# A change to a kernel

A Trainium2 kernel in raw Bass. Each change is traced through the code before it is run; then its result is given, and at the end why.

## The inputs

From the reference program:

~~~python
D_MODEL = 1024
BATCH = 1
SEQ = 512
DEPTH = 1
DEC_BATCH = 1
DEC_SEQ = 64
PAST_LEN = 512
CHUNK = 64
MIX_WIDTH = D_MODEL
R_WIDTH = MIX_WIDTH // 2
R_HEAD = 64
R_HEADS = R_WIDTH // R_HEAD
DECAY_LORA = 64
AAA_LORA = 64
GATE_LORA = 128
R_PROJ = 3 * R_WIDTH + DECAY_LORA + AAA_LORA + GATE_LORA
R_GN_EPS = R_HEAD * 1e-5
M_WIDTH = MIX_WIDTH - R_WIDTH
M_HEADDIM = 64
M_HEADS = M_WIDTH // M_HEADDIM
M_GROUPS = 2
M_STATE = 64
CONV_W = 4
CONV_DIM = M_WIDTH + 2 * M_GROUPS * M_STATE
M_PROJ = M_WIDTH + CONV_DIM + M_HEADS
IN_PROJ = R_PROJ + M_PROJ
N_KEYS = 128
N_EXPERTS = N_KEYS * N_KEYS
P_HEADS = 8
P_QDIM = 256
P_TOPK = 16
PEER_BLOCK = 256
NORM_EPS = 1e-6
kernel_name = 'hymba_rwkv7_mamba2_peer_stream_step'
~~~

The reference program's inputs, by name, type and shape:

~~~text
x_prompt: float32 [1, 512, 1024]
x_sample: float32 [1, 64, 1024]
state_rwkv_shift: float32 [1, 1, 1792]
state_rwkv_wkv: float32 [1, 1, 8, 64, 64]
state_mamba_conv: float32 [1, 1, 3, 768]
state_mamba_ssm: float32 [1, 1, 8, 64, 64]
norm1_w: float32 [1, 1024]
w_in: float32 [1, 1024, 3080]
rwkv_mu: float32 [1, 1792]
rwkv_w0: float32 [1, 512]
rwkv_w2: float32 [1, 64, 512]
rwkv_a0: float32 [1, 512]
rwkv_a2: float32 [1, 64, 512]
rwkv_g2: float32 [1, 128, 512]
rwkv_k_k: float32 [1, 512]
rwkv_k_a: float32 [1, 512]
rwkv_r_k: float32 [1, 8, 64]
rwkv_ln_w: float32 [1, 512]
rwkv_ln_b: float32 [1, 512]
mamba_conv_w: float32 [1, 4, 768]
mamba_conv_b: float32 [1, 768]
mamba_dt_bias: float32 [1, 8]
mamba_A_log: float32 [1, 8]
mamba_D: float32 [1, 8]
mamba_norm_w: float32 [1, 512]
w_out: float32 [1, 1024, 1024]
norm2_w: float32 [1, 1024]
peer_w_q: float32 [1, 1024, 2048]
peer_sub_keys: float32 [1, 2, 128, 128]
peer_u: float32 [1, 16384, 1024]
peer_v: float32 [1, 16384, 1024]
final_norm_w: float32 [1024]
~~~

## The kernel

This version passes the check below. Parts that the changes do not touch are left out, as marked.

~~~python
from collections import namedtuple
from contextlib import ExitStack
import numpy as np
import concourse.bass as bass
from concourse import mybir
F32 = mybir.dt.float32
F32R = mybir.dt.float32r
U32 = mybir.dt.uint32
ALU = mybir.AluOpType
ACT = mybir.ActivationFunctionType
AX_X = mybir.AxisListType.X
P = 128
D_MODEL = 1024
SEQ = 512
DEC_SEQ = 64
TOK = SEQ + DEC_SEQ
HALF = TOK // 2
DT = D_MODEL // P
R_WIDTH = 512
M_WIDTH = 512
HEADS = 8
HD = 64
R_PROJ = 1792
CONV_DIM = 768
CONV_W = 4
RT = R_PROJ // P
XT_ = CONV_DIM // P
ZT = M_WIDTH // P
NCT = RT + XT_ + ZT + 1
# ... lines 30 to 33 left out
NORM_EPS = 1e-6
# ... lines 35 to 41 left out
NT = len(TILES)
LEVELS = 6
HALF_T = 64
JJ = 4
# ... lines 46 to 51 stand in the diff
KEY4, KEY5 = NH * JJ, NH * JJ + AHEAD4
FETCH = 256
C_ID, C_ONE, C_TRI, C_REV, C_DINC, C_DEXC = (P * n for n in range(6))
C_MS = P * 6
# ... lines 56 to 58 left out
def shape_constants():
# ... lines 60 to 63 left out
    c[:, C_ONE:C_ONE + P] = 1
# ... lines 65 to 73 left out
    for n in range(LEVELS):
        b = 1 << n
        low = (s // (2 * b) == t // (2 * b)) & (s // b > t // b)
        c[:, C_LEV + HALF_T * n:C_LEV + HALF_T * (n + 1)] = (low | (s == t)) if n else low
        if n == 0:
            high = (s // 2 == t // 2) & (t > s)
            c[:, C_LTB:C_LTB + HALF_T] = high
# ... lines 81 to 85 left out
def three_products(pe, out, ah, al, bh, bl, first, last):
    pe.matmul(out, ah, bh, start=first, stop=False)
    pe.matmul(out, ah, bl, start=False, stop=False)
    return pe.matmul(out, al, bh, start=False, stop=last)
class Acts:
    def __init__(self, core, ctx, name, x=None):
        self.x = core.sb(name + "_x", [P, DT, TOK], ctx=ctx) if x is None else x
        self.hi = core.sb(name + "_hi", [P, DT, TOK], F32R, ctx=ctx)
        self.lo = core.sb(name + "_lo", [P, DT, TOK], F32R, ctx=ctx)
class Core:
    def __init__(self, nc, ctx, a):
        self.nc, self.ctx, self.a = nc, ctx, a
        self.psum = ctx.enter_context(nc.psum_tensor("banks", [P, 8, 512], F32))
# ... lines 99 to 104 stand in the diff
    def sb(self, name, shape, dt=F32, ctx=None):
        return (ctx or self.ctx).enter_context(self.nc.sbuf_tensor(name, shape, dt))
    def sem(self, name):
        return self.ctx.enter_context(self.nc.semaphore(name))
    def bank(self, n):
        return self.psum[:, n % 8, :]
class Chain:
    def __init__(self, sem):
        self.sem, self.n = sem, 0
    def on(self, eng):
        self.eng = eng
        return self
    def __call__(self, ins):
        ins.then_inc(self.sem, 1)
        self.n += 1
# ... lines 120 to 130 stand in the diff
        self.done = core.sem(name + "_done")
        self.taken = core.sem(name + "_taken")
    def load(self, sp, c):
        if c >= 3:
            sp.wait_ge(self.low, c - 2)
# ... lines 136 to 164 stand in the diff
        self.core, self.which, self.halves, self.b = core, which, halves, bank
        self.sq = core.sb(name + "_sq", [P, 2, TOK], ctx=ctx) if sq is None else sq
        self.ctx, self.name = ctx, name
        self.ny = 2 if halves else DT
# ... lines 169 to 175 stand in the diff
        self.root = core.sb(name + "_root", [P, TOK], ctx=ctx)
        self.inv = core.sb(name + "_inv", [P, TOK], ctx=ctx)
        self.y = core.sb(name + "_y", [P, self.ny, TOK], ctx=ctx)
    def act_squares(self, act, ready=None):
        for dt in range(DT):
            if ready is not None:
                act.wait_ge(*ready(dt))
            if dt >= 2:
                act.wait_ge(self.summed, self.b8 + dt - 1)
            act.activation(self.sq[:, dt % 2, :], self.acts.x[:, dt, :], ACT.Square).then_inc(self.squared, 1)
    def pe_sums(self, pe):
        for dt in range(DT):
            pe.wait_ge(self.squared, self.b8 + dt + 1)
            for half in range(2):
                ins = pe.matmul(self.core.psum[:, self.b + half, 0:HALF], self.core.ones[:, :],
                                self.sq[:, dt % 2, half * HALF:(half + 1) * HALF],
# ... lines 192 to 198 stand in the diff
            act.wait_ge(self.scaled, self.b9 + dt + 2)
            act.activation(self.acts.hi[:, dt, :], self.y[:, dt % 2, :], ACT.Copy).then_inc(self.high, 1)
    def dve(self, dve):
        dve.wait_ge(self.summed, self.b8 + DT)
        for half in range(2):
# ... lines 204 to 210 stand in the diff
            if dt < DT:
                if dt >= self.ny:
                    dve.wait_ge(self.low, self.b8 + dt - 1)
                dve.scalar_tensor_tensor(out=self.y[:, dt % self.ny, :], in0=self.acts.x[:, dt, :],
                                         scalar=self.core.norms[:, self.which, dt:dt + 1],
                                         in1=self.inv[:, :], op0=ALU.mult, op1=ALU.mult).then_inc(self.scaled, 1)
            if self.halves and dt:
                dve.wait_ge(self.high, self.b8 + dt)
                dve.tensor_tensor(self.acts.lo[:, dt - 1, :], self.y[:, (dt - 1) % 2, :],
                                  self.acts.hi[:, dt - 1, :].bitcast(F32), ALU.subtract).then_inc(self.low, 1)
class MixParams:
    def __init__(self, core, ctx):
        self.cst = core.sb("shape_constants", [P, C_N], ctx=ctx)
        self.rows = core.sb("param_rows", [P, 8, R_WIDTH], ctx=ctx)
        self.heads_row = core.sb("mamba_D", [P, HEADS], ctx=ctx)
        self.w2 = core.sb("w2", [P, R_WIDTH], ctx=ctx)
        self.g2 = core.sb("g2", [P, R_WIDTH], ctx=ctx)
        self.loaded = core.sem("mix_params_in")
    def load(self, sp, a):
        for dst, src in ((self.cst[:, :], a["consts"]), (self.rows[:, :, :], a["rows"]),
                         (self.heads_row[:, :], a["mamba_D"]), (self.w2[:, :], a["w2"]), (self.g2[:, :], a["g2"])):
            sp.dma_start(dst, src).then_inc(self.loaded, 16)
class TileRows:
    def __init__(self, core, ctx):
        self.pm = core.sb("pm_in", [P, 2, RT, P], ctx=ctx)
        self.xbc = core.sb("xbc_in", [P, 2, XT_, P], ctx=ctx)
        self.z = core.sb("z_in", [P, 2, ZT, P], ctx=ctx)
        self.dt = core.sb("dt_in", [8, 2, 2, P], ctx=ctx)
        self.pm_in = [core.sem(f"tile_pm_in{n}") for n in range(2)]
        self.mamba_in = [core.sem(f"tile_mamba_in{n}") for n in range(2)]
# ... lines 241 to 247 left out
    def load_z(self, sp, a, i):
        tok, T, rc, xc = TILES[i]
        sp.dma_start(self.z[:, i % 2, :, 0:T], a["z"][:, :, tok:tok + T]).then_inc(self.mamba_in[i % 2], 16)
def project_in(core, following, tiles):
# ... lines 252 to 259 stand in the diff
        tmp = core.sb("tmp1", [P, 2, XWIN], ctx=ctx)
        par = core.sb("par1", [P, 3 * RT + XT_ * (CONV_W + 1 + CONV_W - 1)], ctx=ctx)
        mu, shift_in, = par[:, 0:RT], par[:, RT:2 * RT]
        cw = par[:, 3 * RT:3 * RT + XT_ * CONV_W].rearrange("p (x k) -> p x k", k=CONV_W)
        cb = par[:, 3 * RT + XT_ * CONV_W:3 * RT + XT_ * (CONV_W + 1)]
        cst = par[:, 3 * RT + XT_ * (CONV_W + 1):].rearrange("p (x k) -> p x k", k=CONV_W - 1)
        shift_out = core.sb("shift_out", [P, RT, 2], ctx=ctx)
        conv_out = core.sb("conv_out", [P, XT_, 2, CONV_W - 1], ctx=ctx)
# ... lines 268 to 274 stand in the diff
        mixed = core.sem("row_mixed")
        conved = core.sem("row_conved")
        tails = core.sem("tails_copied")
        silued = core.sem("row_silued")
        dtc = core.sem("dt_act")
        dtv = core.sem("dt_dve")
        stored = core.sem("tails_stored")
        sent = [core.sem(f"row_sent{n}") for n in range(3)]
# ... lines 283 to 294 stand in the diff
                sp.dma_start(dtp[:, 0:2], a["dtp"]).then_inc(par_in, 16)
                gemm.load(sp, 3)
                for c in range(NCT - 1):
                    if c + 4 < NCT:
                        gemm.load(sp, c + 4)
                    if c == 2:
                        following.load(sp, a)
# ... lines 302 to 307 left out
                    else:
                        sp.wait_ge(gemm.taken, c + 2)
# ... lines 310 to 314 left out
                    if c in (RT // 2 + 3, RT + 3):
                        for n in range(c - 6, c - 3):
                            sp.wait_ge(sent[n % 3], 16 * (n // 3 + 1))
                        tiles.load_pm(sp, a, 0, slice(c - 3 - RT // 2, c - 3))
# ... lines 319 to 324 left out
                    if c == NCT - 3:
                        for n in range(RT + XT_ - 3, RT + XT_):
                            sp.wait_ge(sent[n % 3], 16 * (n // 3 + 1))
                        tiles.load_xbc_dt(sp, a, 0)
                for n in range(3):
# ... lines 330 to 335 stand in the diff
                    gemm.split_low(pool, c)
# ... lines 337 to 355 stand in the diff
                link(act.activation(dtp[:, 2:3], dtp[:, 1:2], ACT.Exp))
                def silu(x):
                    act.wait_ge(conved, x + 1)
                    row_free(RT + x)
                    act.activation(out[:, (RT + x) % 3, :], tmp[:, 1, :], ACT.Silu, bias=cb[:, x:x + 1]).then_inc(silued, 1)
                for c in range(-1, NCT - 1):
                    act.wait_ge(gemm.done, c + 2)
                    a0, a1 = gemm.out(c + 1, 0), gemm.out(c + 1, 1)
                    n1 = SEQ - HALF
                    if c < 0:
                        act.activation(dts[:, 0, 0:HALF], a0[0:8, :], ACT.Identity, bias=dtp[:, 0:1]).then_inc(dtc, 1)
# ... lines 367 to 373 stand in the diff
                    elif c < RT:
                        if c >= 2:
                            act.wait_ge(mixed, c - 1)
                        row = pr[:, c % 2, :]
                        act.activation(row[:, SEQ + 1:SEQ + 2], shift_in[:, c:c + 1], ACT.Copy)
                        act.activation(row[:, 1:1 + HALF], a0, ACT.Copy)
                        act.activation(row[:, 1 + HALF:1 + SEQ], a1[:, 0:n1], ACT.Copy)
                        act.activation(row[:, SEQ + 2:], a1[:, n1:], ACT.Copy).then_inc(gemm.taken, 1)
                    elif c < RT + XT_:
# ... lines 383 to 387 left out
                        act.activation(row[:, g + SEQ:g + SEQ + g], cst[:, x, :], ACT.Copy)
                        act.activation(row[:, g:g + HALF], a0, ACT.Copy)
                        act.activation(row[:, g + HALF:g + SEQ], a1[:, 0:n1], ACT.Copy)
                        act.activation(row[:, g + SEQ + g:], a1[:, n1:], ACT.Copy).then_inc(gemm.taken, 1)
                        if x >= 1:
                            silu(x - 1)
                    else:
                        if c == RT + XT_:
                            silu(XT_ - 1)
# ... lines 397 to 411 stand in the diff
                        link(dve.tensor_scalar(dts[:, 0, :], dts[:, 0, :], 0.0, None, ALU.max))
                        link(dve.tensor_tensor(dto[:, 0, :], dts[:, 0, :], dts[:, 1, :], ALU.add))
                        dve.tensor_scalar(dto[:, 1, :], dto[:, 0, :], dtp[:, 2:3], -1.0, ALU.mult, ALU.mult).then_inc(dtv, 1)
                    dve.wait_ge(gemm.taken, c + 2)
                    row = pr[:, c % 2, :]
                    link(dve.tensor_tensor(tmp[:, 0, 0:RWIN], row[:, 0:RWIN], row[:, 1:], ALU.subtract))
# ... lines 418 to 423 left out
                for x in range(XT_):
                    c = RT + x
                    dve.wait_ge(gemm.taken, c + 2)
# ... lines 427 to 480 left out
class Banks:
    def __init__(self, core, jobs):
        self.core = core
        self.done = core.sem("banks_done")
        self.taken = {"act": core.sem("banks_taken_act"), "dve": core.sem("banks_taken_dve")}
        self.number, self.order, count = {}, [], {"act": 0, "dve": 0}
        for n, (name, i, taker) in enumerate(jobs):
            count[taker] += 1
            self.number[name, i] = n
            self.order.append((self.taken[taker], count[taker]))
    def start(self, pe, name, i):
        n = self.number[name, i]
        if n >= 8:
            pe.wait_ge(*self.order[n - 8])
        return self.core.bank(n)
    def finish(self, ins):
        ins.then_inc(self.done, 1)
    def get(self, eng, name, i):
        n = self.number[name, i]
        eng.wait_ge(self.done, n + 1)
        return self.core.bank(n)
    def took(self, ins, name, i):
        ins.then_inc(self.order[self.number[name, i]][0], 1)
    def wait_taken(self, eng, name, i):
        eng.wait_ge(*self.order[self.number[name, i]])
def mix(core, params, rows_of_tile, om):
    nc, a = core.nc, core.a
    with ExitStack() as ctx:
        def sb(name, *shape, dt=F32):
            return core.sb(name, list(shape), dt, ctx)
# ... lines 511 to 523 left out
        mT, inv = m_inv[:, :, 0], m_inv[:, :, 1:3]
# ... lines 525 to 553 left out
        zeroed = core.sem("states_zeroed")
# ... lines 555 to 614 left out
        with nc.Block() as block:
            @block.sync
            def _(sp):
                def load(i):
                    for n in range(2):
                        rows_of_tile.load_pm(sp, a, i, slice(n * RT // 2, (n + 1) * RT // 2))
                    rows_of_tile.load_xbc_dt(sp, a, i)
                    rows_of_tile.load_z(sp, a, i)
# ... lines 623 to 636 left out
            def _(pe):
# ... lines 638 to 652 left out
                def a1(i, tok, T, rc, xc):
# ... lines 654 to 666 left out
                    if i == 0:
                        pe.wait_ge(zeroed, 4)
# ... lines 669 to 729 left out
                def b1(i, tok, T, rc, xc):
# ... lines 731 to 740 left out
                    if T == P:
                        lo, hi = slice(0, HALF_T), slice(HALF_T, P)
# ... lines 743 to 795 left out
                def join(i, tok, T, rc, xc):
                    lo, hi = slice(0, HALF_T), slice(HALF_T, P)
# ... lines 798 to 809 left out
                def b5(i, tok, T, rc, xc):
# ... lines 811 to 813 left out
                    cols = [slice(h * HD, (h + 1) * HD) for h in range(HEADS)]
# ... lines 815 to 872 left out
            def _(act):
# ... lines 874 to 896 left out
                def a2(i, tok, T, rc, xc):
                    o = b.get(act, "cinc", i)
                    o3 = o[0:T, :].rearrange("p (h d) -> p h d", d=HD)
                    act.activation(eneg[0:T], o3, ACT.Exp, scale=-1.0).then_inc(exps, 1)
# ... lines 901 to 908 left out
                    act.activation(small[0:T, 1, :], small[0:T, 0, :], ACT.Sqrt).then_inc(knorm, 1)
# ... lines 910 to 932 left out
                def join(i, tok, T, rc, xc):
                    lo, hi = slice(0, HALF_T), slice(HALF_T, P)
# ... lines 935 to 938 left out
                def level(n):
                    def run(i, tok, T, rc, xc):
# ... lines 941 to 945 left out
                        if n == 4:
                            act.wait_ge(mnorm_in, i + 1)
                            act.activation(msmall[0:T, 3, 0:2], msmall[0:T, 2, 0:2], ACT.Sqrt).then_inc(mnorm, 1)
# ... lines 949 to 956 left out
                def c2(i, tok, T, rc, xc):
                    act.wait_ge(gnorm_in, i + 1)
                    act.activation(small_b[0:T, 5, :], small_b[0:T, 4, :], ACT.Sqrt).then_inc(gnorm, 1)
# ... lines 960 to 964 left out
            def _(pool):
                pool.memset(st[:, 0, :, :], 0.0).then_inc(zeroed, 1)
                pool.memset(ht[:, 0, :, :], 0.0).then_inc(zeroed, 1)
                pool.memset(s0d[:], 0.0).then_inc(zeroed, 1)
                pool.memset(xt[:], 0.0).then_inc(zeroed, 1)
# ... lines 970 to 1023 left out
            def _(dve):
                link = core.chains["dve"].on(dve)
                dve.wait_ge(par_in, 5 * 16)
                dve.wait_ge(zeroed, 4)
# ... lines 1028 to 1097 left out
                def b1(i, tok, T, rc, xc):
# ... lines 1099 to 1103 left out
                    for e in range(2):
                        in_blocks(f"m{e}", i, T, inv[0:T, e, 0], C_LEV)
                    for e in range(2):
                        o = b.get(dve, f"ab{e}", i)[0:T, 0:4 * HALF_T].rearrange("p (q t) -> p q t", t=HALF_T)
                        TT(mT[0:T, e], o, block_mask(C_MSB, T), ALU.mult).then_inc(first_masked, 1)
                        b.took(TT(inv[0:T, e, 1], o, block_mask(C_LTB, T), ALU.mult), f"ab{e}", i)
# ... lines 1110 to 1121 left out
                def level(n):
                    def run(i, tok, T, rc, xc):
                        for e in range(2):
                            in_blocks(f"q{n}{e}", i, T, pq[0:T, e], C_LEV + n * HALF_T)
                        if n == 4:
# ... lines 1127 to 1129 left out
                            TS(msmall[0:T, 2, 0:2], msmall[0:T, 1, 0:2], 1.0 / 256, NORM_EPS, ALU.mult,
                               ALU.add).then_inc(mnorm_in, 1)
                        if n == 5:
                            dve.wait_ge(mnorm, i + 1)
                            dve.reciprocal(msmall[0:T, 1, 0:2], msmall[0:T, 3, 0:2]).then_inc(yinv, 1)
# ... lines 1135 to 1149 left out
                def b5(i, tok, T, rc, xc):
                    o = b.get(dve, "s", i)[:, 0:4 * HD]
                    dve.wait_ge(s0d_rdy, 2 * (i + 1))
                    for e in range(2):
                        es = slice(e * HD, (e + 1) * HD)
# ... lines 1155 to 1158 left out
                def c1(i, tok, T, rc, xc):
# ... lines 1160 to 1164 left out
                    link(TT(os_[0:T], os_[0:T], per_head(small_b[0:T, 1, :], T), ALU.subtract))
# ... lines 1166 to 1168 left out
                def c3(i, tok, T, rc, xc):
                    dve.wait_ge(gnorm, i + 1)
                    dve.reciprocal(small_b[0:T, 6, :], small_b[0:T, 5, :]).then_inc(ginv, 1)
                    if i == NT - 1:
                        scale_outputs(dve, link, i, T)
                run_parts({"A1": a1, "A2": a2, "A2b": a2b, "A3": a3, "A4": a4, "A5": a5, "Y1": y1, "Y2": y2, "Y3": y3, "B1": b1, "S1": s1, "S2": s2, "B5": b5, "C1": c1, "C3": c3,
                           **{f"L{n}": level(n) for n in range(1, LEVELS)}})
def project_out(core, acts, norm, following):
    nc, a = core.nc, core.a
# ... lines 1178 to 1184 stand in the diff
            def _(sp):
                gemm.load(sp, 0)
                gemm.load(sp, 1)
# ... lines 1188 to 1194 stand in the diff
                    following.load(sp, c)
            @block.gpsimd
            def _(pool):
                for c in range(DT):
# ... lines 1199 to 1202 left out
            def _(pe):
                for c in range(DT):
                    gemm.multiply(pe, c, ready=(low, 0) if c == 0 else None)
                norm.pe_sums(pe)
            @block.scalar
            def _(act):
                for dt in range(DT):
                    if dt == 2:
                        gemm.split_high(act, 0)
                    act.activation(acts.hi[:, dt, :], om[:, dt, :], ACT.Copy).then_inc(high, 1)
                for c in range(1, DT):
                    gemm.split_high(act, c)
                for c in range(2):
                    following.split_high(act, c)
                norm.act_squares(act, ready=lambda dt: (gemm.taken, dt + 1))
            @block.vector
            def _(dve):
                for dt in range(DT):
                    dve.wait_ge(high, dt + 1)
# ... lines 1222 to 1228 stand in the diff
                        ins = dve.tensor_tensor(x, gemm.out(c, half), x, ALU.add)
                        ins.then_inc((added, gemm.taken)[half], 1)
                dve.wait_ge(gemm.taken, DT)
def route_jobs(nq):
    jobs, h = [], 0
    for c in range(nq):
        for _ in range(4 if c == 4 else 2 if c > 4 else 0):
# ... lines 1236 to 1239 left out
def route(core, norm, gemm, jobs, sel, numbers, keys, gelu, gelu_sent, sel_out):
    nc, a = core.nc, core.a
    with ExitStack() as ctx:
        def sb(name, *shape, dt=F32):
            return core.sb(name, list(shape), dt, ctx)
        NC = 2 * P_HEADS
        job_of_q = {n: j for j, (kind, n) in enumerate(jobs) if kind == "q"}
# ... lines 1247 to 1267 left out
        ranked, zeroed = core.sem("ranked"), core.sem("scores_zeroed")
# ... lines 1269 to 1272 left out
        def sp_route(sp, spread):
# ... lines 1274 to 1276 left out
            def send(j):
                kind, n = jobs[j]
                if kind == "hidden":
                    sp.wait_ge(gemm.taken, j + 1)
                    sp.dma_start(a["hidden"][n], gelu[:, n % 2, :]).then_inc(gelu_sent[n % 2], 16)
            LAG = 4
            for j in range(len(jobs)):
                if j >= 3:
                    gemm.load(sp, j)
# ... lines 1286 to 1289 left out
        def pool_route(pool, spread):
            pool.memset(sc[:, :, NT - 1, :], 0.0).then_inc(zeroed, 1)
# ... lines 1292 to 1300 left out
        def pe_route(pe, spread):
            def scores(c):
                pe.wait_ge(gemm.taken, job_of_q[c] + 1)
                if c >= 2:
                    pe.wait_ge(s_taken, c - 1)
                for n, (tok, T, _, _) in enumerate(TILES):
                    bank = core.bank(4 + 2 * (c % 2) + n // 4)
# ... lines 1308 to 1327 left out
        def act_route(act, spread):
            def take_scores(c):
                act.wait_ge(s_done, c + 1)
                act.wait_ge(zeroed, 1)
                if c >= 2:
                    act.wait_ge(ranked, c - 1)
                bank = core.bank(4 + 2 * (c % 2))
                act.activation(sc[:, c % 2, 0:4, :], bank.rearrange("p (n k) -> p n k", n=4), ACT.Copy)
                bank = core.bank(5 + 2 * (c % 2))
                act.activation(sc[0:DEC_SEQ, c % 2, 4, :], bank[0:DEC_SEQ, 0:P], ACT.Copy).then_inc(s_taken, 1)
# ... lines 1338 to 1340 left out
            def take_picks():
                for n, (tok, T, _, _) in enumerate(TILES):
                    act.wait_ge(turned, n + 1)
                    act.activation(sel[:, :, tok:tok + T],
                                   core.psum[:, 4 + n % 4, 0:3 * P].rearrange("p (k t) -> p k t", k=3)[:, :, 0:T],
                                   ACT.Copy).then_inc(sel_out, 1)
            norm.act_root(act)
            norm.act_high(act)
            for j, (kind, n) in enumerate(jobs):
# ... lines 1350 to 1355 left out
                act.wait_ge(gemm.done, j + 1)
                if kind == "q":
# ... lines 1358 to 1360 left out
                    act.activation(qT[:, n % 2, HALF:], gemm.out(j, 1), ACT.Copy).then_inc(gemm.taken, 1)
                else:
# ... lines 1363 to 1365 left out
                    act.activation(gelu[:, n % 2, HALF:], gemm.out(j, 1), ACT.Gelu).then_inc(gemm.taken, 1)
# ... lines 1367 to 1370 left out
        def dve_route(dve, spread):
# ... lines 1372 to 1404 left out
            for h in range(P_HEADS):
# ... lines 1406 to 1424 left out
                dve.tensor_tensor(tv[:, h % 2], tv[:, h % 2], gsum[:, :, 1:2].broadcast_to([P, NT, TOPK]),
                                  ALU.subtract).then_inc(e_in, 1)
# ... lines 1427 to 1431 left out
class U:
    def __init__(self, core, ctx):
        self.dram = core.a["u"]
        self.raw = core.sb("u_raw", [P, 2, 2, DT * P], ctx=ctx)
        self.hi = core.sb("u_high", [P, 2, DT * P], F32R, ctx=ctx)
        self.lo = core.sb("u_low", [P, 2, DT * P], F32R, ctx=ctx)
        self.loaded = [core.sem(f"u_in{n}") for n in range(2)]
        self.high, self.low = core.sem("u_high_done"), core.sem("u_low_done")
    def load(self, sp, g, s):
        sp.dma_start(self.raw[:, s], self.dram[bass.ds(g * JJ + 2 * s, 2)].rearrange(
            "c p n -> p c n")).then_inc(self.loaded[s], 16)
    def split_high(self, act, g, jj):
        act.wait_ge(self.loaded[jj // 2], g * 16 + 16)
        act.activation(self.hi[:, jj % 2], self.raw[:, jj // 2, jj % 2], ACT.Copy).then_inc(self.high, 1)
    def split_low(self, pool, g, jj):
        pool.wait_ge(self.high, g * JJ + jj + 1)
        pool.tensor_tensor(self.lo[:, jj % 2], self.raw[:, jj // 2, jj % 2], self.hi[:, jj % 2].bitcast(F32),
                           ALU.subtract).then_inc(self.low, 1)
def spread_gates(core, acts, u, sel, iota, gelu, gelu_sent_ahead, sel_out, gemm):
    nc, a = core.nc, core.a
    with ExitStack() as ctx:
# ... lines 1453 to 1468 left out
        TAKE = {4: (0, 0), 8: (0, 1), 12: (1, 0), 15: (1, 1)}
        SPLIT = {2: (1, 0), 9: (0, 1)}
        DTS = 4 * DT // PER
# ... lines 1472 to 1480 left out
        def first_load(sp):
            for s in range(2):
                sp.dma_start(u.raw[:, s, 0], a["u"][KEY5 + s]).then_inc(u_in[s], 16)
        def sp_spread(sp):
# ... lines 1485 to 1497 left out
            def load_first_keys():
                sp.wait_ge(u_low, 2 * steps + 1)
                sp.dma_start(u.raw[:, 0, 0], a["u"][0]).then_inc(u_in[0], 16)
                sp.dma_start(u.raw[:, 0, 1], a["u"][1]).then_inc(u.loaded[0], 16)
# ... lines 1502 to 1515 left out
        def low(pool, it, s):
            pool.wait_ge(u_high, it * 2 + s + 1)
            pool.tensor_tensor(ul[:, s], u.raw[:, s, 0], uh[:, s].bitcast(F32), ALU.subtract).then_inc(u_low, 1)
# ... lines 1519 to 1521 left out
        def pool_spread(pool):
# ... lines 1523 to 1526 left out
            pool.sem_inc(u.low, 1)
            u.split_low(pool, 0, 1)
        def pe_spread(pe):
            pe.sem_inc(hid_done, 4)
            pe.wait_ge(sel_out, NT)
            with pe.Fori(0, steps) as it:
                for g in range(PER):
                    s, half, dt0 = g * DTS // (2 * DT), g * DTS // DT % 2, g * DTS % DT
                    if dt0 == 0:
                        pe.wait_ge(u_low, it * 2 + s + 1 + 2)
                        pe.wait_ge(gelu_done, it * 4 + 2 * s + half + 1)
                    cols = slice(half * HALF, (half + 1) * HALF)
# ... lines 1539 to 1544 left out
                    if g == 0:
                        pe.wait_ge(gemm.taken, gemm.count)
# ... lines 1547 to 1553 left out
        def split(act, it, s):
            act.wait_ge(u_in[s], 16 * it + 16)
            act.wait_ge(hid_done, it * 4 + 2 * s + 2)
            act.activation(uh[:, s], u.raw[:, s, 0], ACT.Copy).then_inc(u_high, 1)
# ... lines 1558 to 1563 left out
        def first_high(act):
            act.wait_ge(u_in[0], 16)
            act.activation(uh[:, 0], u.raw[:, 0, 0], ACT.Copy).then_inc(u_high, 1)
# ... lines 1567 to 1575 left out
        def act_spread(act):
            def step(it, last):
                for g in range(PER):
# ... lines 1579 to 1587 left out
                    act.activation(stage[:, b, :, r * FOUR:(r + 1) * FOUR, :], src, ACT.Copy).then_inc(staged, 1)
                    if g in TAKE:
                        s, half = TAKE[g]
                        act.wait_ge(hid_done, it * 4 + 2 * s + half + 1 + 4)
# ... lines 1592 to 1603 left out
            act.sem_inc(u.high, 1)
# ... lines 1605 to 1651 left out
def experts(core, acts, u, route, spread, following):
    nc, a = core.nc, core.a
    with ExitStack() as ctx:
        def sb(name, *shape, dt=F32):
            return core.sb(name, list(shape), dt, ctx)
        OUTS = 2 * DT
        QW = D_MODEL // 4
        wh, wl = sb("w_high", P, 2, JJ, TOK, dt=F32R), sb("w_low", P, 2, JJ, TOK, dt=F32R)
# ... lines 1660 to 1676 left out
        def groups(whole, loaded, before=None, after=None, align=None):
# ... lines 1678 to 1700 left out
        def sp_whole(sp, g, par, first, last):
            for s in range(2):
                if not first:
                    sp.wait_ge(u.low, (g - 1) * JJ + 2 * s + 2)
# ... lines 1705 to 1725 left out
        def split_v_high(act, g, q):
            act.wait_ge(v_in[q], g * 16 + 16)
            act.wait_ge(out_done, g * OUTS + 4 * q + 4 + OUTS)
            act.activation(vh[:, q], v_raw[:, q], ACT.Copy).then_inc(v_high, 1)
        def split_v_low(dve, g, q):
            dve.wait_ge(v_high, g * 4 + q + 1)
            dve.tensor_tensor(vl[:, q], v_raw[:, q], vh[:, q].bitcast(F32), ALU.subtract).then_inc(v_low, 1)
        def hidden(pe, g):
            for jj in range(JJ):
                n = g * JJ + jj
                pe.wait_ge(u.low, n + 1)
                pe.wait_ge(gelu_done, n + 1)
                for half in range(2):
                    o = core.psum[:, 2 * (jj % 2) + half, 0:HALF]
                    cols = slice(half * HALF, (half + 1) * HALF)
# ... lines 1741 to 1745 left out
        def out(pe, g, par):
            for k in range(OUTS):
                dt, half, q = k // 2, k % 2, k // 4
                if k % 4 == 0:
                    pe.wait_ge(v_low, g * 4 + q + 1)
                pe.wait_ge(out_added, g * OUTS + k + 1)
                o = core.psum[:, 4 + k % 4, 0:HALF]
                for jj in range(JJ):
                    if k == 0:
                        pe.wait_ge(w_low, g * JJ + jj + 1 + 2)
                    w = slice(jj * QW + dt % 2 * P, jj * QW + dt % 2 * P + P)
                    cols = slice(half * HALF, (half + 1) * HALF)
                    ins = three_products(pe, o, vh[:, q, w], vl[:, q, w], wh[:, par, jj, cols],
                                         wl[:, par, jj, cols], jj == 0, jj == JJ - 1)
                ins.then_inc(out_done, 1)
# ... lines 1761 to 1766 left out
        def gated_high(act, g, par, jj):
# ... lines 1768 to 1770 left out
            act.activation(wh[:, par, jj, :], prod[:, jj % 2, :], ACT.Copy).then_inc(w_high, 1)
# ... lines 1772 to 1798 left out
        def gated_low(dve, g, par, jj):
            dve.wait_ge(w_high, g * JJ + jj + 1)
            dve.tensor_tensor(wl[:, par, jj, :], prod[:, jj % 2, :], wh[:, par, jj, :].bitcast(F32),
                              ALU.subtract).then_inc(w_low, 1)
# ... lines 1803 to 1816 left out
        def add_out(dve, g, q):
            for k in range(4 * q, 4 * q + 4):
                x = acts.x[:, k // 2, (k % 2) * HALF:(k % 2 + 1) * HALF]
                dve.wait_ge(out_done, g * OUTS + k + 1 + O2)
                dve.tensor_tensor(x, core.psum[:, 4 + k % 4, 0:HALF], x, ALU.add).then_inc(out_added, 1)
        norm = Norm(core, following, "n3", acts, 2, False, 0, sq=prod)
# ... lines 1823 to 1846 left out
        with nc.Block() as block:
            @block.sync
            def _(sp):
                groups(sp_whole, sp_loaded, sp_before)(sp)
            @block.gpsimd
            def _(pool):
# ... lines 1853 to 1860 left out
            def _(pe):
# ... lines 1862 to 1865 left out
            def _(act):
                groups(act_whole, act_loaded, act_before, act_after)(act)
            @block.vector
            def _(dve):
                groups(dve_whole, dve_loaded, dve_before, dve_after)(dve)
        return norm
def finish(core, norm):
# ... lines 1873 to 1875 left out
    with nc.Block() as block:
        @block.sync
        def _(sp):
            for dt in range(DT):
                sp.wait_ge(norm.scaled, norm.b9 + dt + 2)
                sp.dma_start(a["y"][:, dt, :], norm.y[:, dt, :]).then_inc(stored, 16)
            sp.wait_ge(stored, 16 * DT)
        @block.scalar
        def _(act):
            norm.act_root(act)
        @block.vector
        def _(dve):
            norm.dve(dve)
def build(nc, a):
    with ExitStack() as ctx:
        core = Core(nc, ctx, a)
# ... lines 1892 to 1897 left out
        acts = Acts(core, ctx, "res", x)
        u = U(core, ctx)
        with ExitStack() as inner:
# ... lines 1901 to 1905 left out
            with ExitStack() as both:
                jobs = route_jobs(2 * P_HEADS)
                tiles = [a["w_q"][n] if kind == "q" else a["u"][KEY4 + n] for kind, n in jobs]
                norm = Norm(core, both, "n2", acts, 1, True, 4)
# ... lines 1910 to 1914 left out
        norm = experts(core, acts, u, routing, spread, ctx)
# ... lines 1916 to 1924 left out
def lay_out(inp):
# ... lines 1926 to 1936 left out
    w_in = f["w_in"][0]
    z0, x0, d0 = R_PROJ, R_PROJ + M_WIDTH, R_PROJ + M_WIDTH + CONV_DIM
    pad = np.zeros((D_MODEL, P - HEADS), w_in.dtype)
    w_in = np.concatenate([w_in[:, :R_PROJ], w_in[:, x0:d0], w_in[:, z0:x0], w_in[:, d0:], pad], 1)
# ... lines 1941 to 1984 left out
~~~

## The check

Each version is built for the chip and then run in the instruction-level simulator with its race detector on. The run must end, and the outputs must be finite and agree with the reference within bounds. A version can fail by a data race, a semaphore race, a deadlock, NaN or inf, wrong values, a read of memory that it has not written, or a refusal by the build. The simulator fills memory that was never written with NaN and refuses most reads of bytes that still belong to an earlier tile.

## Change 1, to the kernel above

~~~diff
--- before.py
+++ after.py
@@ -46,6 +46,8 @@
 NG = N_KEYS // JJ
 TB = 32
 G_STEPS = TOK // (2 * TB)
+EARLY = 3
+X_LOADS = [(0, 0, 2), (0, 2, 5), (0, 5, 8), (1, 0, 8)]
 AHEAD5 = 2 * G_STEPS
 AHEAD4 = 38
 NH = NG - (AHEAD4 + AHEAD5) // JJ
@@ -99,6 +101,8 @@
         self.ident = self.sb("ident", [P, P])
         self.ones = self.sb("ones", [P, P])
         self.norms = self.sb("norms", [P, 3, DT])
+        self.eps = self.sb("norm_eps", [P, 1])
+        self.x_in = [self.sem(f"x_in{n}") for n in range(4)]
         self.norm_sems = [self.sem("norm_" + n) for n in
                           ("squared", "summed", "meaned", "rooted", "scaled", "high", "low")]
         self.chains = {name: Chain(self.sem(name + "_chain")) for name in ("pe", "act", "pool", "dve")}
@@ -120,11 +124,12 @@
         self.eng.wait_ge(self.sem, self.n)
 class Gemm:
     def __init__(self, core, ctx, name, acts, count, dram, banks=(0, 1, 2, 3)):
+        self.ring = len(banks) // 2
         self.acts = acts
         self.core, self.count, self.dram, self.banks = core, count, dram, banks
         self.raw = core.sb(name + "_raw", [P, 3, DT * P], ctx=ctx)
-        self.wh = core.sb(name + "_wh", [P, 2, DT * P], F32R, ctx=ctx)
-        self.wl = core.sb(name + "_wl", [P, 2, DT * P], F32R, ctx=ctx)
+        self.wh = core.sb(name + "_wh", [P, self.ring, DT * P], F32R, ctx=ctx)
+        self.wl = core.sb(name + "_wl", [P, self.ring, DT * P], F32R, ctx=ctx)
         self.loaded = [core.sem(f"{name}_loaded{n}") for n in range(3)]
         self.high = core.sem(name + "_high")
         self.low = core.sem(name + "_low")
@@ -136,29 +141,90 @@
         sp.dma_start(self.raw[:, c % 3, :], self.dram[c]).then_inc(self.loaded[c % 3], 16)
     def split_high(self, act, c):
         act.wait_ge(self.loaded[c % 3], 16 * (c // 3 + 1))
-        if c >= 2:
-            act.wait_ge(self.done, c - 1)
-        act.activation(self.wh[:, c % 2, :], self.raw[:, c % 3, :], ACT.Copy).then_inc(self.high, 1)
+        if c >= self.ring:
+            act.wait_ge(self.done, c - self.ring + 1)
+        act.activation(self.wh[:, c % self.ring, :], self.raw[:, c % 3, :], ACT.Copy).then_inc(self.high, 1)
     def split_low(self, pool, c):
         pool.wait_ge(self.high, c + 1)
-        pool.tensor_tensor(self.wl[:, c % 2, :], self.raw[:, c % 3, :],
-                           self.wh[:, c % 2, :].bitcast(F32), ALU.subtract).then_inc(self.low, 1)
+        pool.tensor_tensor(self.wl[:, c % self.ring, :], self.raw[:, c % 3, :],
+                           self.wh[:, c % self.ring, :].bitcast(F32), ALU.subtract).then_inc(self.low, 1)
     def multiply(self, pe, c, ready=None):
+        self.can_multiply(pe, c)
+        if ready is None:
+            for half in range(2):
+                for dt in range(DT):
+                    ins = self.product(pe, c, half, dt)
+        else:
+            for dt in range(DT):
+                pe.wait_ge(ready[0], ready[1] + dt + 1)
+                for half in range(2):
+                    ins = self.product(pe, c, half, dt)
+        ins.then_inc(self.done, 1)
+    def multiply_half(self, pe, c, half, norm=None):
+        if half == 0:
+            self.can_multiply(pe, c)
+        for dt in range(DT):
+            if norm:
+                pe.wait_ge(norm.low, norm.b16 + half * DT + dt + 1)
+            ins = self.product(pe, c, half, dt)
+        if half:
+            ins.then_inc(self.done, 1)
+    def can_multiply(self, pe, c):
         pe.wait_ge(self.low, c + 1)
-        if c >= 2:
-            pe.wait_ge(self.taken, c - 1)
-        halves, dts = range(2), range(DT)
-        order = [(half, dt) for half in halves for dt in dts] if ready is None else [
-            (half, dt) for dt in dts for half in halves]
-        for half, dt in order:
-            if ready is not None and half == 0:
-                pe.wait_ge(ready[0], ready[1] + dt + 1)
-            cols, w = slice(half * HALF, (half + 1) * HALF), slice(dt * P, (dt + 1) * P)
-            ins = three_products(pe, self.out(c, half), self.wh[:, c % 2, w], self.wl[:, c % 2, w],
-                                 self.acts.hi[:, dt, cols], self.acts.lo[:, dt, cols], dt == 0, dt == DT - 1)
-        ins.then_inc(self.done, 1)
+        if c >= self.ring:
+            pe.wait_ge(self.taken, c - self.ring + 1)
+    def product(self, pe, c, half, dt):
+        cols, w = slice(half * HALF, (half + 1) * HALF), slice(dt * P, (dt + 1) * P)
+        return three_products(pe, self.out(c, half), self.wh[:, c % self.ring, w], self.wl[:, c % self.ring, w],
+                              self.acts.hi[:, dt, cols], self.acts.lo[:, dt, cols], dt == 0, dt == DT - 1)
     def out(self, c, half):
-        return self.core.psum[:, self.banks[2 * (c % 2) + half], 0:HALF]
+        return self.core.psum[:, self.banks[2 * (c % self.ring) + half], 0:HALF]
+class HalfNorm:
+    def __init__(self, core, ctx, name, acts, which, bank):
+        self.core, self.acts, self.which, self.b = core, acts, which, bank
+        self.sq = core.sb(name + "_sq", [P, 4, HALF], ctx=ctx)
+        self.root = core.sb(name + "_root", [P, 2, HALF], ctx=ctx)
+        self.inv = core.sb(name + "_inv", [P, 2, HALF], ctx=ctx)
+        self.y = core.sb(name + "_y", [P, 4, HALF], ctx=ctx)
+        self.squared, self.summed, _, self.rooted, self.scaled, self.high, self.low = core.norm_sems
+        self.b16, self.b18, self.b2 = which * 2 * DT, which * 2 * (DT + 1), which * 2
+    def x(self, half, dt):
+        return self.acts.x[:, dt, half * HALF:(half + 1) * HALF]
+    def act_square(self, act, half, dt):
+        n = half * DT + dt
+        if n >= 4:
+            act.wait_ge(self.summed, self.b16 + n - 3)
+        act.activation(self.sq[:, n % 4], self.x(half, dt), ACT.Square).then_inc(self.squared, 1)
+    def pe_sum(self, pe, half, dt):
+        n = half * DT + dt
+        pe.wait_ge(self.squared, self.b16 + n + 1)
+        pe.matmul(self.core.psum[:, self.b + half, 0:HALF], self.core.ones[:, :], self.sq[:, n % 4],
+                  start=dt == 0, stop=dt == DT - 1).then_inc(self.summed, 1)
+    def act_root(self, act, half):
+        act.wait_ge(self.summed, self.b16 + (half + 1) * DT)
+        act.activation(self.root[:, half], self.core.psum[:, self.b + half, 0:HALF], ACT.Sqrt,
+                       bias=self.core.eps[:, 0:1], scale=1.0 / D_MODEL).then_inc(self.rooted, 1)
+    def act_high(self, act, half, dt):
+        act.wait_ge(self.scaled, self.b18 + half * (DT + 1) + dt + 2)
+        act.activation(self.acts.hi[:, dt, half * HALF:(half + 1) * HALF], self.y[:, (half * DT + dt) % 4],
+                       ACT.Copy).then_inc(self.high, 1)
+    def dve_half(self, dve, half):
+        b = half * DT
+        dve.wait_ge(self.rooted, self.b2 + half + 1)
+        dve.reciprocal(self.inv[:, half], self.root[:, half]).then_inc(self.scaled, 1)
+        dve.wait_ge(self.scaled, self.b18 + half * (DT + 1) + 1)
+        for dt in range(DT + 1):
+            if dt < DT:
+                if b + dt >= 4:
+                    dve.wait_ge(self.low, self.b16 + b + dt - 3)
+                dve.scalar_tensor_tensor(out=self.y[:, (b + dt) % 4], in0=self.x(half, dt),
+                                         scalar=self.core.norms[:, self.which, dt:dt + 1], in1=self.inv[:, half],
+                                         op0=ALU.mult, op1=ALU.mult).then_inc(self.scaled, 1)
+            if dt:
+                dve.wait_ge(self.high, self.b16 + b + dt)
+                dve.tensor_tensor(self.acts.lo[:, dt - 1, half * HALF:(half + 1) * HALF], self.y[:, (b + dt - 1) % 4],
+                                  self.acts.hi[:, dt - 1, half * HALF:(half + 1) * HALF].bitcast(F32),
+                                  ALU.subtract).then_inc(self.low, 1)
 class Norm:
     def __init__(self, core, ctx, name, acts, which, halves, bank, sq=None):
         self.acts = acts
@@ -169,7 +235,7 @@
         if halves:
             self.make_room()
         self.squared, self.summed, self.meaned, self.rooted, self.scaled, self.high, self.low = core.norm_sems
-        self.b8, self.b9 = which * DT, which * (DT + 1)
+        self.b8, self.b9 = (which + 1) * DT, (which + 1) * (DT + 1)
     def make_room(self):
         core, ctx, name = self.core, self.ctx, self.name
         self.mean = core.sb(name + "_mean", [P, TOK], ctx=ctx)
@@ -192,7 +258,7 @@
                                 start=dt == 0, stop=dt == DT - 1)
             ins.then_inc(self.summed, 1)
     def act_root(self, act):
-        act.wait_ge(self.meaned, 2 * (self.which + 1))
+        act.wait_ge(self.meaned, 2 * self.which)
         act.activation(self.root[:, :], self.mean[:, :], ACT.Sqrt).then_inc(self.rooted, 1)
     def act_high(self, act):
         for dt in range(DT):
@@ -204,7 +270,7 @@
             cols = slice(half * HALF, (half + 1) * HALF)
             dve.tensor_scalar(self.mean[:, cols], self.core.psum[:, self.b + half, 0:HALF],
                               1.0 / D_MODEL, NORM_EPS, ALU.mult, ALU.add).then_inc(self.meaned, 1)
-        dve.wait_ge(self.rooted, self.which + 1)
+        dve.wait_ge(self.rooted, self.which + 2)
         dve.reciprocal(self.inv[:, :], self.root[:, :]).then_inc(self.scaled, 1)
         dve.wait_ge(self.scaled, self.b9 + 1)
         for dt in range(DT + 1):
@@ -252,8 +318,9 @@
     nc, a = core.nc, core.a
     with ExitStack() as ctx:
         acts = Acts(core, ctx, "in")
-        norm = Norm(core, ctx, "n1", acts, 0, True, 4)
-        gemm = Gemm(core, ctx, "in", acts, NCT, [a["w_in"][c] for c in (NCT - 1, *range(NCT - 1))])
+        norm = HalfNorm(core, ctx, "n1", acts, 0, 4)
+        gemm = Gemm(core, ctx, "in", acts, NCT, [a["w_in"][c] for c in (NCT - 1, *range(NCT - 1))],
+                    banks=(0, 1, 2, 3, 6, 7))
         out = core.sb("row_out", [P, 3, XWIN], ctx=ctx)
         pr = core.sb("pr", [P, 2, RWIN + 1], ctx=ctx)
         px = core.sb("px", [P, 2, XWIN + CONV_W - 1], ctx=ctx)
@@ -268,7 +335,6 @@
         dtp = core.sb("dtp", [8, 4], ctx=ctx)
         dts = core.sb("dts", [8, 3, TOK], ctx=ctx)
         dto = core.sb("dt_out", [8, 2, TOK], ctx=ctx)
-        x_in = [core.sem(f"x_in{n}") for n in range(4)]
         ones_in, norms_in = core.sem("ones_in"), core.sem("norms_in")
         par_in = core.sem("par_in")
         zeroed = core.sem("pads_zeroed")
@@ -283,12 +349,15 @@
         with nc.Block() as block:
             @block.sync
             def _(sp):
-                for n in range(4):
-                    sp.dma_start(acts.x[:, 2 * n:2 * n + 2, :], a["x"][:, 2 * n:2 * n + 2]).then_inc(x_in[n], 16)
+                for n, (half, d0, d1) in enumerate(X_LOADS):
+                    cols = slice(half * HALF, (half + 1) * HALF)
+                    sp.dma_start(acts.x[:, d0:d1, cols], a["x"][:, d0:d1, cols]).then_inc(core.x_in[n], 16)
                     if n == 0:
                         sp.dma_start(core.ones[:, :], a["consts"][:, C_ONE:C_ONE + P]).then_inc(ones_in, 16)
-                sp.dma_start(core.norms[:, :, :], a["norms"]).then_inc(norms_in, 16)
-                for c in range(3):
+                    if n == 2:
+                        gemm.load(sp, 0)
+                        sp.dma_start(core.norms[:, :, :], a["norms"]).then_inc(norms_in, 16)
+                for c in range(1, 3):
                     gemm.load(sp, c)
                 sp.dma_start(core.ident[:, :], a["consts"][:, C_ID:C_ID + P]).then_inc(par_in, 16)
                 sp.dma_start(par[:, :], a["par1"]).then_inc(par_in, 16)
@@ -330,6 +399,7 @@
                     sp.wait_ge(sent[n], 16 * ((NCT - 1) // 3))
             @block.gpsimd
             def _(pool):
+                pool.memset(core.eps[:, :], NORM_EPS).then_inc(zeroed, 1)
                 pool.memset(pr[:, :, 0:1], 0.0).then_inc(zeroed, 1)
                 pool.memset(px[:, :, 0:CONV_W - 1], 0.0).then_inc(zeroed, 1)
                 for c in range(NCT):
@@ -337,19 +407,39 @@
             @block.tensor
             def _(pe):
                 pe.wait_ge(ones_in, 16)
-                norm.pe_sums(pe)
-                for c in range(NCT):
-                    gemm.multiply(pe, c, ready=(norm.low, norm.b8) if c == 0 else None)
+                for half in range(2):
+                    for dt in range(DT):
+                        norm.pe_sum(pe, half, dt)
+                for half in range(2):
+                    for c in range(EARLY):
+                        gemm.multiply_half(pe, c, half, norm if c == 0 else None)
+                for c in range(EARLY, NCT):
+                    gemm.multiply(pe, c)
             @block.scalar
             def _(act):
                 link = core.chains["act"].on(act)
-                norm.act_squares(act, ready=lambda dt: (x_in[dt // 2], 16))
-                norm.act_root(act)
-                gemm.split_high(act, 0)
-                gemm.split_high(act, 1)
-                norm.act_high(act)
+                act.wait_ge(zeroed, 1)
+                act.activation(norm.root[:, 0, 0:1], core.eps[:, 0:1], ACT.Sqrt)
+                for half in range(2):
+                    for dt in range(DT):
+                        act.wait_ge(core.x_in[[n for n, (h, d0, d1) in enumerate(X_LOADS) if h == half and dt < d1][0]], 16)
+                        norm.act_square(act, half, dt)
+                        if half and dt == 3:
+                            norm.act_root(act, 0)
+                    if half == 0:
+                        gemm.split_high(act, 0)
+                for dt in range(DT):
+                    norm.act_high(act, 0, dt)
+                    if dt == 2:
+                        gemm.split_high(act, 1)
+                    if dt == 4:
+                        norm.act_root(act, 1)
+                    if dt == 6:
+                        gemm.split_high(act, 2)
+                for dt in range(DT):
+                    norm.act_high(act, 1, dt)
                 act.wait_ge(par_in, 48)
-                act.wait_ge(zeroed, 2)
+                act.wait_ge(zeroed, 3)
                 def row_free(c):
                     if c >= 3:
                         act.wait_ge(sent[c % 3], 16 * (c // 3))
@@ -367,7 +457,7 @@
                         act.activation(dts[:, 0, HALF:], a1[0:8, :], ACT.Identity, bias=dtp[:, 0:1]).then_inc(gemm.taken, 1)
                         act.wait_ge(dtc, 1)
                         act.wait_ge(gemm.taken, 1)
-                        gemm.split_high(act, 2)
+                        gemm.split_high(act, 3)
                         link(act.activation(dts[:, 1, :], dts[:, 0, :], ACT.Abs))
                         link(act.activation(dts[:, 2, :], dts[:, 1, :], ACT.Exp, scale=-1.0))
                         act.activation(dts[:, 1, :], dts[:, 2, :], ACT.Ln, bias=1.0).then_inc(dtc, 1)
@@ -397,15 +487,16 @@
                         row_free(c)
                         act.activation(out[:, c % 3, 0:HALF], a0, ACT.Silu)
                         act.activation(out[:, c % 3, HALF:TOK], a1, ACT.Silu).then_inc(gemm.taken, 1)
-                    if 0 <= c < NCT - 3:
-                        gemm.split_high(act, c + 3)
+                    if 0 <= c < NCT - 4:
+                        gemm.split_high(act, c + 4)
             @block.vector
             def _(dve):
                 link = core.chains["dve"].on(dve)
                 dve.wait_ge(norms_in, 16)
-                norm.dve(dve)
+                for half in range(2):
+                    norm.dve_half(dve, half)
                 dve.wait_ge(par_in, 48)
-                dve.wait_ge(zeroed, 2)
+                dve.wait_ge(zeroed, 3)
                 for c in range(RT):
                     if c == 2:
                         dve.wait_ge(dtc, 2)
@@ -1178,7 +1269,6 @@
     with ExitStack() as ctx:
         gemm = Gemm(core, ctx, "wout", acts, DT, a["w_out"])
         om = acts.x
-        x_in = [core.sem(f"res_in{n}") for n in range(4)]
         high, low, added = core.sem("o_high"), core.sem("o_low"), core.sem("res_added")
         with nc.Block() as block:
             @block.sync
@@ -1188,7 +1278,7 @@
                 gemm.load(sp, 2)
                 for n in range(4):
                     sp.wait_ge(low, 2 * n + 2)
-                    sp.dma_start(acts.x[:, 2 * n:2 * n + 2, :], a["x"][:, 2 * n:2 * n + 2]).then_inc(x_in[n], 16)
+                    sp.dma_start(acts.x[:, 2 * n:2 * n + 2, :], a["x"][:, 2 * n:2 * n + 2]).then_inc(core.x_in[n], 16)
                 for c in range(3, DT):
                     gemm.load(sp, c)
                 for c in range(3):
@@ -1222,7 +1312,7 @@
                     dve.tensor_tensor(acts.lo[:, dt, :], om[:, dt, :], acts.hi[:, dt, :].bitcast(F32),
                                       ALU.subtract).then_inc(low, 1)
                 for c in range(DT):
-                    dve.wait_ge(x_in[c // 2], 16)
+                    dve.wait_ge(core.x_in[c // 2], 32)
                     dve.wait_ge(gemm.done, c + 1)
                     for half in range(2):
                         x = acts.x[:, c, half * HALF:(half + 1) * HALF]
~~~

### Trace

1. The hunks in order.
- Constants: `EARLY = 3` and `X_LOADS` with four entries.
- Core: new SBUF tensor `eps` [P,1]; four semaphores `core.x_in`.
- Gemm: `ring = len(banks)//2`; `wh` and `wl` get `ring` slots; `split_high`, `split_low`, `can_multiply`, `product` and `out` index by `ring`; `multiply_half` is new.
- `HalfNorm`: new class with `sq`, `root`, `inv`, `y` in halves, PSUM banks 4 and 5, and the shared norm semaphores.
- Norm: bases `b8`, `b9` and the waits on `meaned` and `rooted` are moved.
- project_in: uses `HalfNorm`, banks (0,1,2,3,6,7), x loaded in four pieces, one more `zeroed` increment, new PE and Activation orders, splits moved from c+3 to c+4.
- project_out: `x_in` becomes `core.x_in` with a wait of 32.

2. Input pieces. `X_LOADS` covers half 0 with dt 0-1, 2-4 and 5-7, and half 1 with dt 0-7, so all of x is written. The index expression picks the first n with `h == half and dt < d1`: half 0 gives 0,0,1,1,1,2,2,2 and half 1 gives 3. Each semaphore has one DMA in this phase, so 16 means landed. In project_out each gets one more DMA, and `wait_ge(core.x_in[c // 2], 32)` needs both full counts. The first DMA finished long before, since the squares waited on it. Both counts agree.

3. Is `eps` written before use? The pool's first instruction is `memset(core.eps...).then_inc(zeroed, 1)`, and Activation does `wait_ge(zeroed, 1)` before the early Sqrt. The three increments come from one queue, eps first. The later waits become 3 on both engines, matching three memsets. The bias is a [P,1] SBUF operand, which ACTIVATE takes.

4. Does the early Sqrt into `root[:, 0, 0:1]` race with `act_root(0)`, which overwrites it? Both are on Activation, a strict FIFO. Between them stands `wait_ge(self.summed, 8)`, whose chain runs through `squared` increments by Activation instructions issued after the early Sqrt. The DVE reads `root` only after `rooted` 1. The overwrite is ordered.

5. Squares and sums. n = 0..3 fill the four `sq` slots. n = 4 waits summed 1, n = 8 waits 5, n = 15 waits 12; each is the PE read of n-4. PE sum n waits squared n+1. After half 1 dt 3, Activation waits summed 8, and squares 0-7 are already issued. Beyond these the PE needs only `ones_in`, whose load SP issues with no wait, so this moves. `act_root(0)` reads bank 4 while the PE writes bank 5: different banks. `act_root(1)` waits 16, and all 16 squares are issued by then.

6. DVE halves. Half 0: rooted 1, reciprocal makes scaled 1, and the wait for 1 covers the same-engine read of `inv`. dt 0 makes scaled 2, and `act_high(0,0)` waits 2. At dt 1 the DVE waits high 1 and makes low 1. dt 4 waits low 1, made at dt 1. Half 0 ends at scaled 9, low 8. Half 1 waits rooted 2 and then scaled 10. Its dt 0 writes slot 0 after low 5, the last user n = 4. `act_high(1,0)` waits 9+0+2 = 11, the reciprocal's 10 plus one. Final counts are squared 16, summed 16, rooted 2, scaled 18, high 16, low 16.

7. Do the later norms start from those counts? which = 1: b8 = 16, b9 = 18, meaned wait 2, rooted wait 3. which = 2: b8 = 24, b9 = 27, meaned 4, rooted 4. HalfNorm never increments `meaned`, and `2 * self.which` allows for that. All fit.

8. Can the Activation order deadlock against the PE? After the sums, the PE takes chunk 0 half 0, needing `gemm.low` 1 and norm.low 1..8. `split_high(0)` comes after half 0's squares and needs load 0, issued by SP with no wait. `split_high(1)` and `(2)` need only loads, because c < ring. `act_high` depends on the DVE, the DVE on `high` and `rooted`, and neither on the GEMM. The PE then reaches chunks 1 and 2 half 0, then half 1 with norm.low 9..16. SP stops at `gemm.load(3)` for low 1, which the pool gives. Nothing circles.

9. Ring of three. Chunk 3 writes `wh` slot 0 after done 1 and bank 0 after taken 1. `done` is incremented only when half is 1, so done 1 means both halves of chunk 0. Pool's `wl` slot write follows `high` c+1, which itself followed the done wait. Banks: chunks 0, 1, 2 use 0/1, 2/3, 6/7, and the norm keeps 4/5. The open groups of chunks 0-2 each have a bank of their own, so no start flag clears another's bits.

10. The splits moved one later. c = -1 splits 3, c = 0 splits 4, and the last is c = NCT-5 = 20, splitting 24. With NCT = 25 all chunks are covered. The load needed, c+4, is issued at the top of SP's iteration c, one iteration later than the load c+3 needed before. Does SP's iteration c-1 then wait on something Activation makes only after that split? A mixed row c-1 needs `taken` from Activation's iteration c-1. A conv row needs `silu(x - 1)`, issued in iteration c before the split; at c = RT+XT_ `silu(XT_ - 1)` also precedes it. A z row waits taken c+1, from iteration c-1. The printed sends wait only on earlier rows. Lines 302-307 and 310-314 are partly unseen, but the semaphores printed order it. In raw slots, load 4 waits low 2, the last reader of slot 1.

11. Space is worth adding up. `wh` and `wl` add 8192 B and `mean` frees 2304 B. In project_in: acts 55296; norm 4608+2304+2304+4608 = 13824; gemm 36864; rows and small tensors (XWIN 579, RWIN 577) 6948+4624+4656+4632+360+112+144+16+6912+4608 = 33012; core 1124; tile rows 26624; params 20512 plus constants of about 5.6 KB, whose `C_N` is left out. That is about 192900 B. If `x` (18432 B), allocated in the left-out lines of `build`, is live too, the sum is about 211300 B against about 212,800. It fits, narrowly, with the constant width inferred.

12. Values. Sqrt(sum/1024 + eps), reciprocal, times x and weight is the same norm; only the affine moved to Activation. `product` keeps the same slices and start/stop flags, and `multiply` keeps both orders.

13. Weighing. No count, slot or bank disagrees. The riskiest new access is chunk 3's reuse of slot 0 and bank 0 while early halves were split in time; it is closed by `if half: ins.then_inc(self.done, 1)` with `wait_ge(self.taken, c - self.ring + 1)`. What remains is the narrow space total. The forecast is a pass.

Verdict before the run: it passes the check (chance of passing: 84 in 100).

### Result

The version passed the check. It also gave the right result on a Trainium2 chip.

## Why change 1 passed

A near version failed with a semaphore race:

~~~text
SemaphoreRace: Activation (I-1546) waits for semaphore $100 x_in0 >= 16, which can be met by SP (I-52) (incremented it to 16) and also by SP (I-59) (incremented it to 32): on hardware the wait may pass after either.
~~~

From that version to this one:

~~~diff
--- before.py
+++ after.py
@@ -48,4 +48,5 @@
 G_STEPS = TOK // (2 * TB)
 EARLY = 3
+X_LOADS = [(0, 0, 2), (0, 2, 5), (0, 5, 8), (1, 0, 8)]
 AHEAD5 = 2 * G_STEPS
 AHEAD4 = 38
@@ -349,12 +350,10 @@
             @block.sync
             def _(sp):
-                for half in range(2):
+                for n, (half, d0, d1) in enumerate(X_LOADS):
                     cols = slice(half * HALF, (half + 1) * HALF)
-                    for n in range(4):
-                        sp.dma_start(acts.x[:, 2 * n:2 * n + 2, cols], a["x"][:, 2 * n:2 * n + 2, cols]).then_inc(
-                            core.x_in[n], 16)
-                        if half == 0 and n == 0:
-                            sp.dma_start(core.ones[:, :], a["consts"][:, C_ONE:C_ONE + P]).then_inc(ones_in, 16)
-                    if half == 0:
+                    sp.dma_start(acts.x[:, d0:d1, cols], a["x"][:, d0:d1, cols]).then_inc(core.x_in[n], 16)
+                    if n == 0:
+                        sp.dma_start(core.ones[:, :], a["consts"][:, C_ONE:C_ONE + P]).then_inc(ones_in, 16)
+                    if n == 2:
                         gemm.load(sp, 0)
                         sp.dma_start(core.norms[:, :, :], a["norms"]).then_inc(norms_in, 16)
@@ -424,5 +423,5 @@
                 for half in range(2):
                     for dt in range(DT):
-                        act.wait_ge(core.x_in[dt // 2], 16 * (half + 1))
+                        act.wait_ge(core.x_in[[n for n, (h, d0, d1) in enumerate(X_LOADS) if h == half and dt < d1][0]], 16)
                         norm.act_square(act, half, dt)
                         if half and dt == 3:
@@ -1314,5 +1313,5 @@
                                       ALU.subtract).then_inc(low, 1)
                 for c in range(DT):
-                    dve.wait_ge(core.x_in[c // 2], 48)
+                    dve.wait_ge(core.x_in[c // 2], 32)
                     dve.wait_ge(gemm.done, c + 1)
                     for half in range(2):
~~~

The easiest place to break is the split load of `acts.x`. The near version ran `for half in range(2)` over four pieces, each incrementing `core.x_in[n]`. Two DMAs of the same phase therefore shared each semaphore, and SP had no wait between them. Activation waited `16 * (half + 1)`. The message names `x_in0 >= 16`, which I-52 or I-59 can meet. These are likely the half-0 and half-1 loads of piece 0.

The rule comes from the message and the Trainium skill's DMA page. DMAs finish independently on up to 16 engines, so a later DMA's early increments can fill the count of an earlier one. Two DMAs in flight must not share a semaphore on which a wait counts only one of them.

`X_LOADS` has four entries for four semaphores, and `.then_inc(core.x_in[n], 16)` runs once for each in `project_in`. Activation waits for 16 on entries 0, 1, 2 and 3, so 16 can only mean that piece. The second increment of each comes in `project_out`, behind `sp.wait_ge(low, 2 * n + 2)` and long after the squares waited for 16. The Vector wait for 32 (48 in the near version) then has a single meaning. The near version was not run on a chip here.

The trace in hindsight. The forecast was right. Step 2 decided it: it counted one DMA per semaphore in this phase, which is exactly what the near version lacks. It could have stated the two-in-flight rule by name. Steps 6 and 7 recount correctly: scaled 18, low 16, then bases 16/18 and 24/27. Step 10 rested partly on left-out lines. Step 11 rested on `C_N`, the window widths, and the guess that the outer `x` is live. The pass settles that the kernel fits, but not the exact total.

To carry over. When a load is cut into more pieces, count the DMAs that increment each semaphore before its first wait. Give each piece that is waited for alone while another is in flight its own semaphore, and recompute later waits on the reused ones.
